# A change to a kernel

A Trainium2 kernel in Tile. Each change is traced through the code before it is run; then its result is given, and at the end why.

## The inputs

From the reference program:

~~~python
D_MODEL = 1024
BATCH = 1
SEQ = 256
DEPTH = 1
CONV_WIDTH = 512
CONV_KERNEL = 31
N_HEADS = 8
QK_NOPE_DIM = 64
QK_ROPE_DIM = 32
V_HEAD_DIM = 64
Q_LORA_RANK = 384
KV_LORA_RANK = 256
ROPE_THETA = 10000.0
Q_BLOCK = 128
QK_HEAD_DIM = QK_NOPE_DIM + QK_ROPE_DIM
MLA_WIDTH = N_HEADS * V_HEAD_DIM
D_FF = 2816
FFN_KERNEL = 3
N_BRANCHES = 2
NORM_EPS = 1e-6
IN_SPLITS = (2 * CONV_WIDTH, Q_LORA_RANK, KV_LORA_RANK, QK_ROPE_DIM, N_BRANCHES * D_MODEL)
D_IN = 2 * CONV_WIDTH + Q_LORA_RANK + KV_LORA_RANK + QK_ROPE_DIM + N_BRANCHES * D_MODEL
DEPTH_2 = 2
N_META = 16
N_MIXERS = 2
SB_HEADS = 16
SB_HEAD_DIM = D_MODEL // SB_HEADS
LRU_WIDTH = D_MODEL
LRU_BLOCKS = 8
LRU_BLOCK_DIM = LRU_WIDTH // LRU_BLOCKS
CONV_WIDTH_2 = 4
LRU_C = 8.0
D_FF_2 = 4 * D_MODEL
EPS = 1e-6
N_SB_LAYERS = (DEPTH_2 + 1) // 2
N_LRU_LAYERS = DEPTH_2 // 2
_drawn_inputs = setup_inputs
def setup_inputs(seed=0):
    out = dict(first_inputs(seed))
    for name, value in second_inputs(seed + 1).items():
        if name != "x":
            out[name + "_2"] = value
    return out
def setup_inputs(seed=0):
    import zlib
    import numpy as np
    out = dict(_drawn_inputs(seed))
    spreads = {}
    factors = {'norm1_g': 5.263,
     'conv_dw_b': 2.981,
     'conv_ln_g': 4.969,
     'conv_ln_b': 5.7,
     'b_conv_out': 3.214,
     'q_norm_g': 8.0,
     'kv_norm_g': 8.0,
     'norm2_g': 3.275,
     'ffn_dw_b': 3.198,
     'norm_mix_2': 3.075,
     'lru_conv_b_2': 24.9,
     'lru_b_rg_2': 124.831,
     'lru_b_ig_2': 29.64,
     'norm_final_2': 23.736,
     'norm_mlp_2': 4.487}
    for name, (base, spread) in spreads.items():
        noise = np.random.default_rng([zlib.crc32(name.encode()), seed]).standard_normal(out[name].shape)
        drawn = base * np.exp(spread * noise) if base else spread * noise
        out[name] = __import__('jax').numpy.asarray(drawn.astype(out[name].dtype))
    for name, factor in factors.items():
        out[name] = (out[name] * factor).astype(out[name].dtype)
    return out
~~~

## The kernel

This version passes the check below.

~~~python
from collections import deque
from contextlib import ExitStack
import numpy as np
import concourse.bass as bass
import concourse.tile as tile
from concourse import mybir
F32 = mybir.dt.float32
F32R = mybir.dt.float32r
I32 = mybir.dt.int32
AF = mybir.ActivationFunctionType
ALU = mybir.AluOpType
AX = mybir.AxisListType
EVERYWHERE = {AF.Identity, AF.Copy, AF.Square, AF.Abs, AF.Relu}
PSUM = bass.MemoryType.PSUM
P = 128
D = 1024
S = 256
NM = 16
T = S + NM
KD = D // P
EPS = 1e-6
UB = 16
HB = 8
N_RAW = 3
N_SPLIT = 6
LOOK = 4
GELU_AT = 4
Y_AT = {4: (0,), 5: (1, 2), 6: (3, 4, 5), 7: (6, 7)}
REC_GATES = {3: (0,), 4: (1,), 5: (2, 3), 6: (4,), 7: (5, 6)}
NATIVE = {"w_uq", "w_ukv", "w_g"}
NAT_GATES = (1, 5, 9, 13)
NB = (3, 3, 2, 1, 5, 14)
WARM = 5
HEADS = 8
FF = 2816
NFF = FF // P
SB_HEADS = 16
NH2 = 4096 // P
MLA_SCALE = 96.0 ** -0.5
NEG = -1e30
VEC = {}
_off = 0
for _n, _c in (("norm1_g", 8), ("conv_dw_w", 4 * 31), ("conv_dw_b", 4), ("conv_ln_g", 4),
               ("conv_ln_b", 4), ("b_conv_out", 8), ("q_norm_g", 3), ("kv_norm_g", 2),
               ("norm2_g", 8), ("ffn_dw_w", 3 * 44), ("ffn_dw_b", 44), ("norm_f_g", 8),
               ("mix0", 8), ("mix1", 8), ("mlp0", 8), ("mlp1", 8), ("lru_conv_w", 32),
               ("lru_conv_b", 8), ("lru_b_rg", 8), ("lru_b_ig", 8), ("lru_lambda", 8),
               ("norm_final", 8)):
    VEC[_n] = (_off, _c)
    _off += _c
NVEC = _off
CST = {}
_off = 0
for _n, _c in (("ident", 128), ("negtri", 128), ("comb", 128), ("mask", 432),
               ("freq", 1), ("phase", 1)):
    CST[_n] = (_off, _c)
    _off += _c
NCST = _off
def constants():
    c = np.zeros((P, NCST), np.float32)
    def put(name, a):
        o, n = CST[name]
        c[:, o:o + n] = a
    i = np.arange(P)
    put("ident", np.eye(P))
    put("negtri", -(i[:, None] >= i[None, :]).astype(np.float32))
    comb = np.zeros((P, P), np.float32)
    for r in range(64, 128):
        comb[r, 64 + (r % 32)] = 1.0
        comb[r, 96 + (r % 32)] = 1.0
    put("comb", comb)
    tri = np.where(i[:, None] >= i[None, :], NEG, 0.0)
    mask = np.zeros((P, 432))
    mask[:, 0:128] = tri
    mask[:, 272:400] = tri
    mask[:, 416:432] = tri[:, :16]
    put("mask", mask)
    inv = (1.0 / (np.float32(10000.0) ** (np.arange(0, 32, 2, dtype=np.float32) / np.float32(32)))).astype(np.float32)
    f = np.zeros(P, np.float32)
    ph = np.full(P, np.pi / 2, np.float32)
    for r in range(64, 128):
        f[r] = inv[r % 16]
    ph[96:112] = np.pi
    ph[112:128] = 0.0
    put("freq", f[:, None])
    put("phase", ph[:, None])
    return c
def cut(*sizes):
    edges = np.cumsum((0,) + sizes)
    assert edges[-1] == 8
    return [list(range(a, b)) for a, b in zip(edges, edges[1:])]
GROUPS = {
    "w_mla": cut(4, 1, 1, 1, 1), "w_co": cut(4, 1, 1, 1, 1), "w_out": cut(4, 1, 1, 1, 1),
    "w_down": cut(2, 1, 1, 1, 1, 1, 1), "sb_o": cut(5, 1, 1, 1), "down0": cut(2, 1, 1, 1, 1, 1, 1),
    "lru_out": cut(6, 1, 1), "down1": cut(2, 1, 1, 1, 1, 1, 1),
}
def weight_plan():
    plan = []
    def cols(name, c0, nk):
        for k in range(nk):
            plan.append((name, k, c0))
    def groups(name, nk):
        for ms in GROUPS[name]:
            for k in range(nk):
                for m in ms:
                    plan.append((name, k, m * P))
    for c in range(4):
        cols("w_a", (6 + 4 + c) * P, 8)
        cols("w_a", (6 + c) * P, 8)
    for m in range(6):
        cols("w_a", m * P, 8)
    for m in range(8):
        cols("w_uq", m * P, 3)
    for m in range(4):
        cols("w_ukv", m * P, 2)
    for k in range(2):
        for m in range(4):
            plan.append(("w_ukv", k, 512 + m * P))
    for m in range(16):
        cols("w_g" if m in NAT_GATES else "w_a", (14 + m) * P, 8)
    groups("w_mla", 4)
    groups("w_co", 4)
    groups("w_out", 8)
    for j in range(NFF):
        cols("w_up", j * P, 8)
        cols("w_up", FF + j * P, 8)
    groups("w_down", NFF)
    for p in range(8):
        for s in range(3):
            cols("sb_qkv", s * D + p * P, 8)
    groups("sb_o", 8)
    for m in range(NH2):
        cols("up0", m * P, 8)
    groups("down0", NH2)
    for m in range(8):
        cols("lru_in", D + m * P, 8)
    for m in range(8):
        cols("lru_in", m * P, 8)
    groups("lru_out", 8)
    for m in range(NH2):
        cols("up1", m * P, 8)
    groups("down1", NH2)
    return plan
PLAN = weight_plan()
NBLK = len(PLAN)
NU = (NBLK + UB - 1) // UB
class Stream:
    def __init__(self, nc, w_ap, raw_pool, split_pool):
        self.nc, self.w = nc, w_ap
        self.raw_pool, self.split_pool = raw_pool, split_pool
        self.raw, self.half, self.done = {}, {}, {}
        self.n_dma = self.n_half = self.pos = 0
        self.nhalf = (NBLK + HB - 1) // HB
    def dma(self):
        u = self.n_dma
        if u >= NU:
            return
        t = self.raw_pool.tile([P, UB * P], F32, tag="raw", name=f"raw{u}")
        n = min(UB, NBLK - u * UB) * P
        self.nc.sync.dma_start(out=t[:, :n], in_=self.w[u][:, :n])
        self.raw[u] = t
        self.done[u] = 0
        self.n_dma += 1
    def dma_first(self):
        t = self.raw[0] = self.raw_pool.tile([P, UB * P], F32, tag="raw", name="raw0")
        self.done[0] = 0
        self.n_dma = 1
        for o in range(0, UB * P, 512):
            self.nc.sync.dma_start(out=t[:, o:o + 512], in_=self.w[0][:, o:o + 512])
            yield
    def parts(self, h, src, n, step, what):
        hi, lo = self.half[h]
        for q in range(0, n, step):
            r = slice(q, q + step)
            if what & 1:
                self.nc.scalar.copy(out=hi[:, r], in_=src[:, r])
            if what & 2:
                self.nc.vector.tensor_tensor(out=lo[:, r], in0=src[:, r], in1=hi[:, r].bitcast(F32),
                                             op=ALU.subtract)
    def native(self, h):
        return PLAN[h * HB][0] in NATIVE
    def split(self):
        h = self.n_half
        if h >= self.nhalf or h - N_SPLIT >= self.pos // HB:
            return False
        per = UB // HB
        u = h // per
        while self.n_dma <= u:
            self.dma()
        n = min(HB, NBLK - h * HB) * P
        o = (h % per) * HB * P
        src = self.raw[u][:, o:o + n]
        if self.native(h):
            self.half[h] = (src, None)
        else:
            hi = self.split_pool.tile([P, HB * P], F32R, tag="wh", name=f"wh{h}")
            lo = self.split_pool.tile([P, HB * P], F32R, tag="wl", name=f"wl{h}")
            self.half[h] = (hi, lo)
            if h == 0:
                self.first = (src, n)
            else:
                self.parts(h, src, n, 512 if h < 2 else n, 3)
            self.done[u] += 1
        self.n_half += 1
        self.refill()
        return True
    def refill(self):
        per = UB // HB
        while self.raw:
            u = min(self.raw)
            if self.done[u] < min(per, self.nhalf - u * per):
                break
            del self.raw[u]
            self.dma()
    def ahead(self, look=LOOK):
        self.refill()
        while self.n_half < self.pos // HB + look:
            if not self.split():
                break
    def take(self, key, n=1):
        b = self.pos
        for i in range(n):
            assert PLAN[b + i] == key if n == 1 else PLAN[b + i][0] == key, (PLAN[b + i], key)
        h, o = divmod(b, HB)
        assert o + n <= HB
        while self.n_half <= h:
            assert self.split()
        hi, lo = self.half[h]
        self.pos += n
        if self.pos % HB == 0:
            del self.half[h]
            if lo is None:
                self.done[h // (UB // HB)] += 1
        r = slice(o * P, (o + n) * P)
        return hi[:, r], None if lo is None else lo[:, r]
def build(tc, wall, x_t, meta_t, pos, vec, cst, gw, out):
    nc = tc.nc
    ctx = ExitStack()
    with ctx:
        ctx.enter_context(tc.manual_schedule(engines={mybir.EngineType.PE, mybir.EngineType.SP}))
        enter = ctx.enter_context
        raw_pool = enter(tc.tile_pool(name="raw", bufs=N_RAW))
        split_pool = enter(tc.tile_pool(name="split", bufs=N_SPLIT))
        one = enter(tc.tile_pool(name="one", bufs=1))
        row = enter(tc.tile_pool(name="row", bufs=1))
        tmp = enter(tc.tile_pool(name="tmp", bufs=2))
        ps = enter(tc.tile_pool(name="ps", bufs=1, space=PSUM))
        bg = deque()
        def psum(tag, bufs):
            return ps.tile([P, 512], F32, tag="ps", bufs=8, name="ps_" + tag)
        def mm_tile():
            return psum("mm", 3)
        def t272(tag, bufs=2, dt=F32):
            return tmp.tile([P, T], dt, tag=tag, bufs=bufs, name=tag)
        vec_t = one.tile([P, NVEC], F32, name="vec_t")
        cst_t = one.tile([P, NCST], F32, name="cst_t")
        xres = one.tile([P, KD, T], F32, name="xres")
        w = Stream(nc, wall, raw_pool, split_pool)
        def v(name, i=0, n=1):
            o, _ = VEC[name]
            return vec_t[:, o + i:o + i + n]
        def c(name):
            o, n = CST[name]
            return cst_t[:, o:o + n]
        ident = c("ident")
        ones = one.tile([P, P], F32, name="ones")
        ident_r = one.tile([P, P], F32R, name="ident_r")
        nones_r = one.tile([P, P], F32R, name="nones_r")
        ntri_r = one.tile([P, P], F32R, name="ntri_r")
        mask_r = one.tile([P, 432], F32R, name="mask_r")
        def tables(name):
            i = nc.scalar.preload_act_table_set(name)
            tc.stamp_issue_order_token(i.ins, "tables")
        def act(out, in_, func, **kw):
            i = nc.scalar.activation(out=out, in_=in_, func=func, **kw)
            if func not in EVERYWHERE:
                tc.stamp_issue_order_token(i.ins, "tables")
            return i
        def operand(tag, n=KD):
            h = one.tile([P, n, T], F32R, tag=tag + "h", name=tag + "h")
            l = one.tile([P, n, T], F32R, tag=tag + "l", name=tag + "l")
            return h, l
        def split(src, hi, lo):
            nc.scalar.copy(out=hi, in_=src)
            nc.vector.tensor_tensor(out=lo, in0=src, in1=hi.bitcast(F32), op=ALU.subtract)
        def split_v(src, hi, lo):
            nc.vector.tensor_copy(hi, src)
            nc.vector.tensor_tensor(out=lo, in0=src, in1=hi.bitcast(F32), op=ALU.subtract)
        def split_g(src, g, hi, lo):
            act(out=hi, in_=src, func=AF.Identity, scale=g)
            nc.vector.scalar_tensor_tensor(out=lo, in0=src, scalar=g, in1=hi.bitcast(F32),
                                           op0=ALU.mult, op1=ALU.subtract)
        def split_c(src, k, hi, lo):
            act(out=hi, in_=src, func=AF.Identity, scale=k)
            nc.vector.scalar_tensor_tensor(out=lo, in0=src, scalar=k, in1=hi.bitcast(F32),
                                           op0=ALU.mult, op1=ALU.subtract)
        def tt(out_, a, b, op=ALU.mult):
            return nc.vector.tensor_tensor(out=out_, in0=a, in1=b, op=op)
        def stt(out_, a, s, b, op0, op1):
            return nc.vector.scalar_tensor_tensor(out=out_, in0=a, scalar=s, in1=b, op0=op0, op1=op1)
        def mm(out_, lhsT, rhs, start, stop):
            nc.tensor.matmul(out=out_, lhsT=lhsT, rhs=rhs, start=start, stop=stop,
                             skip_group_check=True)
        def product(out_, key, x, start, stop):
            wh, wl = w.take(key)
            if wl is None:
                mm(out_, wh, x, start, stop)
                return
            xh, xl = x
            mm(out_, wh, xh, start, False)
            mm(out_, wl, xh, False, False)
            mm(out_, wh, xl, False, stop)
        def linear(name, col, xs, nk, out_, n_bg=0, look=LOOK):
            w.ahead(look)
            for k in range(nk):
                product(out_, (name, k, col), xs(k), k == 0, k == nk - 1)
            w.ahead(look)
            for _ in range(min(n_bg, len(bg))):
                bg.popleft()()
        def linear_groups(name, xs, nk, n, each, between=None):
            for ms in GROUPS[name]:
                outs = {m: mm_tile() for m in ms}
                w.ahead()
                for k in range(nk):
                    if between:
                        between(ms[0], k)
                    for m in ms:
                        product(outs[m][:, :n], (name, k, m * P), xs(k), k == 0, k == nk - 1)
                    if k % 2:
                        w.ahead()
                w.ahead()
                for m in ms:
                    each(m, outs[m][:, :n])
        def sq_acc(acc, src, first, scale=1.0):
            n = src.shape[-1]
            if first:
                act(out=acc, in_=src, func=AF.Square, scale=scale)
                return
            s = t272("sq")
            act(out=s[:, :n], in_=src, func=AF.Square, scale=scale)
            tt(acc, acc, s[:, :n], ALU.add)
        def rsqrt_row(total, dst, n_feat, bias=None):
            bias = eps_t if bias is None else bias
            r = t272("rt", 1)
            n = dst.shape[-1]
            act(out=r[:, :n], in_=total, func=AF.Ln, scale=1.0 / n_feat, bias=bias)
            act(out=dst, in_=r[:, :n], func=AF.Exp, scale=-0.5)
            q = t272("sq")
            act(out=r[:, :n], in_=total, func=AF.Identity, scale=1.0 / n_feat, bias=bias)
            i = act(out=q[:, :n], in_=dst, func=AF.Square)
            tc.stamp_issue_order_token(i.ins, "tables")
            stt(q[:, :n], q[:, :n], -0.5, r[:, :n], ALU.mult, ALU.mult)
            stt(dst, q[:, :n], 1.5, dst, ALU.add, ALU.mult)
        def rms_row(acc, dst, n_feat):
            n = dst.shape[-1]
            t = psum("tr", 2)
            mm(t[:, :n], ones, acc, True, True)
            rsqrt_row(t[:, :n], dst, n_feat)
        eps_t = one.tile([P, 1], F32, name="eps_t")
        eps2_t = one.tile([P, 1], F32, name="eps2_t")
        eps_ones = one.tile([P, P], F32, name="eps_ones")
        pos_i = one.tile([P, S], I32, name="pos_i")
        R = NM
        rstd = t272("rstd", 1)
        ah, al = operand("A")
        with tc.manual_schedule(), tc.tile_pool(name="pro", bufs=1) as pro:
            nc.scalar.dma_start(out=vec_t[:, 0:8], in_=vec[:, 0:8])
            first = w.dma_first()
            for k in range(0, KD, 2):
                nc.sync.dma_start(out=xres[:, k:k + 2, R:], in_=x_t[:, k:k + 2, :])
                if k < 4:
                    next(first)
            nc.sync.dma_start(out=vec_t[:, 8:], in_=vec[:, 8:])
            for _ in first:
                pass
            w.dma()
            nc.sync.dma_start(out=cst_t, in_=cst)
            nc.sync.dma_start(out=pos_i, in_=pos)
            nc.sync.dma_start(out=xres[:, :, 0:R], in_=meta_t)
            w.dma()
            nc.vector.memset(ones, 1.0)
            nc.vector.memset(eps_t, EPS)
            nc.gpsimd.memset(eps2_t, EPS * EPS)
            nc.gpsimd.memset(eps_ones, EPS)
            warm_x = pro.tile([P, 512], F32, tag="warm", name="warm_x")
            nc.vector.memset(warm_x, 1.0)
            warm = psum("z", 2)
            for i in range(WARM):
                mm(warm, ones, warm_x, True, True)
            tables("natural_log_exp_and_others")
            sq = [pro.tile([P, 2, S], F32, tag="sq%d" % k, name="sq%d" % k) for k in range(4)]
            def x_split(k):
                split_g(xres[:, k, R:], v("norm1_g", k), ah[:, k, :S], al[:, k, :S])
            for k in range(2):
                x_split(k)
            w.split()
            w.parts(0, *w.first, 512, 3)
            for k in range(2, KD):
                x_split(k)
            w.split()
            for k in range(4):
                act(out=sq[k], in_=xres[:, 2 * k:2 * k + 2, R:], func=AF.Square)
            for k in range(1, 4):
                tt(sq[0], sq[0], sq[k], ALU.add)
            sq0 = t272("acc", 1)[:, :S]
            tt(sq0, sq[0][:, 0, :], sq[0][:, 1, :], ALU.add)
        nc.scalar.copy(out=ident_r, in_=ident)
        act(out=nones_r, in_=ones, func=AF.Identity, scale=-1.0)
        nc.scalar.copy(out=ntri_r, in_=c("negtri"))
        nc.scalar.copy(out=mask_r, in_=c("mask"))
        def xa(k):
            return ah[:, k, :S], al[:, k, :S]
        b1 = ExitStack()
        ph = b1.enter_context(tc.tile_pool(name="ph", bufs=1))
        def pt(shape, name, dt=F32, bufs=1):
            return ph.tile(shape, dt, tag=name, name=name, bufs=bufs)
        upad = pt([P, 4, S + 30], "upad")
        cacc = pt([P, 4, S], "cacc")
        t1 = pt([P, 8, S], "t1")
        t2 = pt([P, 8, S], "t2")
        qp = pt([P, HEADS, S], "qp")
        kp = pt([P, HEADS, S], "kp")
        vt = pt([P, 2, 512], "vt")
        cs = pt([P, S], "cs")
        qc = pt([P, 5, S], "qc")
        if not {"w_uq", "w_ukv"} <= NATIVE:
            qh = pt([P, 5, S], "qh", F32R)
            ql = pt([P, 5, S], "ql", F32R)
        whalf = pt([P, 4 * 31], "whalf")
        nc.gpsimd.memset(upad, 0.0)
        ang = pt([P, S], "csq")
        rnd = pt([P, S], "kvr")
        def rope_factors():
            nc.vector.tensor_copy(ang, pos_i)
            nc.vector.tensor_scalar(out=ang, in0=ang, scalar1=c("freq"), scalar2=None, op0=ALU.mult)
            nc.vector.tensor_scalar(out=rnd, in0=ang, scalar1=float(np.float32(1 / (2 * np.pi))),
                                    scalar2=12582912.0, op0=ALU.mult, op1=ALU.add)
            nc.vector.tensor_scalar(out=rnd, in0=rnd, scalar1=-12582912.0, scalar2=None, op0=ALU.add)
            c1 = 6.28125
            c2 = float(np.float32(np.floor((2 * np.pi - c1) * 2 ** 21) / 2 ** 21))
            c3 = float(np.float32(2 * np.pi - c1 - c2))
            for cc in (c1, c2, c3):
                stt(ang, rnd, -cc, ang, ALU.mult, ALU.add)
            nc.vector.tensor_scalar(out=ang, in0=ang, scalar1=c("phase"), scalar2=None, op0=ALU.add)
            nc.vector.tensor_scalar(out=rnd, in0=ang, scalar1=float(np.float32(np.pi)), scalar2=None,
                                    op0=ALU.is_gt)
            for cc in (c1, c2, c3):
                stt(ang, rnd, -cc, ang, ALU.mult, ALU.add)
            nc.vector.tensor_scalar(out=ang, in0=ang, scalar1=3.1415925, scalar2=-3.1415925,
                                    op0=ALU.min, op1=ALU.max)
            act(out=cs, in_=ang, func=AF.Sin)
        nc.vector.tensor_scalar(out=whalf, in0=v("conv_dw_w", 0, 124), scalar1=0.5, scalar2=None,
                                op0=ALU.mult)
        def paced(i):
            tc.stamp_issue_order_token(i.ins, "conv")
        def conv_tap(ch, j):
            wj = whalf[:, ch * 31 + j:ch * 31 + j + 1]
            if j == 0:
                act(out=cacc[:, ch, :], in_=upad[:, ch, 0:S], func=AF.Identity,
                                     scale=wj, bias=v("conv_dw_b", ch))
            else:
                paced(nc.vector.scalar_tensor_tensor(
                    out=cacc[:, ch, :], in0=upad[:, ch, j:j + S], scalar=wj, in1=cacc[:, ch, :],
                    op0=ALU.mult, op1=ALU.add))
        def glu(ch, tg, pv):
            stt(tg[:, :S], tg[:, :S], 1.0, pv[:, :S], ALU.add, ALU.mult)
            paced(tt(upad[:, ch, 15:15 + S], tg[:, :S], rstd[:, :S]))
            for j in range(31):
                bg.append(lambda ch=ch, j=j: conv_tap(ch, j))
        for ch in range(4):
            pg = mm_tile()
            linear("w_a", (10 + ch) * P, xa, 8, pg[:, :S], n_bg=NB[0])
            tg = t272("ta", 3)
            def gate(tg=tg, pg=pg):
                paced(tt(tg[:, :S], pg[:, :S], rstd[:, :S]))
                act(out=tg[:, :S], in_=tg[:, :S], func=AF.Tanh, scale=0.5)
            if ch == 1:
                t = psum("tr", 2)
                mm(t[:, :S], ones, sq0, True, True)
                rsqrt_row(t[:, :S], rstd[:, :S], D)
                tables("exp_and_others")
                held[2]()
                glu(0, held[0], held[1])
            if ch:
                gate()
            pv = mm_tile()
            linear("w_a", (6 + ch) * P, xa, 8, pv[:, :S], n_bg=NB[0])
            if ch == 0:
                held = (tg, pv, gate)
                continue
            glu(ch, tg, pv)
        tables("trig_and_small")
        rope_factors()
        tables("natural_log_exp_and_others")
        ssq = [psum("tr", 2), psum("tr", 2)]
        sqs = []
        def add_sq(m):
            mm(ssq[int(m >= 3)][:, :S], ones, sqs[m][:, :S], m in (0, 3), m in (2, 4))
        for m in range(5):
            p_ = mm_tile()
            linear("w_a", m * P, xa, 8, p_[:, :S], n_bg=NB[1])
            g = v("q_norm_g", m) if m < 3 else v("kv_norm_g", m - 3)
            act(out=qc[:, m, :], in_=p_[:, :S], func=AF.Identity, scale=g)
            s_ = pt([P, S], "sqq", bufs=3)
            act(out=s_, in_=p_[:, :S], func=AF.Square)
            if m < 3 and "w_uq" not in NATIVE:
                split(qc[:, m, :], qh[:, m, :], ql[:, m, :])
            if m > 1:
                add_sq(m - 2)
            sqs.append(s_)
        kr_p = mm_tile()
        linear("w_a", 5 * P, xa, 8, kr_p[:, :S], n_bg=NB[1])
        csr = pt([P, S], "csr")
        tt(csr, cs, rstd[:, :S])
        krp = pt([P, S], "krp")
        tt(krp, kr_p[:, :S], csr)
        add_sq(3)
        add_sq(4)
        csq = pt([P, S], "csq")
        kvr = pt([P, S], "kvr")
        for t, n, dst in ((ssq[0], 384, csq), (ssq[1], 256, kvr)):
            q = t272("xn")
            tt(q[:, :S], t[:, :S], rstd[:, :S])
            tt(q[:, :S], q[:, :S], rstd[:, :S])
            rsqrt_row(q[:, :S], dst, n)
        tt(csq, csq, csr)
        tt(kvr, kvr, rstd[:, :S])
        for m in range(3, 5):
            tt(qc[:, m, :], qc[:, m, :], kvr)
            if "w_ukv" not in NATIVE:
                split(qc[:, m, :], qh[:, m, :], ql[:, m, :])
        def xq(k):
            return qc[:, k, :] if "w_uq" in NATIVE else (qh[:, k, :], ql[:, k, :])
        def xkv(k):
            return qc[:, 3 + k, :] if "w_ukv" in NATIVE else (qh[:, 3 + k, :], ql[:, 3 + k, :])
        tables("exp_and_others")
        for h in range(HEADS):
            p_ = mm_tile()
            linear("w_uq", h * P, xq, 3, p_[:, :S], n_bg=NB[2])
            paced(stt(qp[:, h, :], p_[:, :S], MLA_SCALE, csq, ALU.mult, ALU.mult))
        kr2 = psum("tr", 2)
        mm(kr2[:, :S], c("comb"), krp, True, True)
        nc.scalar.copy(out=kp[64:128, :, :], in_=kr2[64:128, None, :S].to_broadcast([64, HEADS, S]))
        for m in range(4):
            p_ = mm_tile()
            linear("w_ukv", m * P, xkv, 2, p_[:, :S], n_bg=NB[3])
            nc.scalar.copy(out=kp[0:64, 2 * m, :], in_=p_[0:64, :S])
            nc.scalar.copy(out=kp[0:64, 2 * m + 1, :], in_=p_[64:128, :S])
        pv2 = [mm_tile(), mm_tile()]
        for k in range(2):
            wh, wl = w.take("w_ukv", 4)
            for a in range(2):
                ra = slice(a * P, (a + 1) * P)
                if wl is None:
                    mm(pv2[a], xkv(k)[:, ra], wh, k == 0, k == 1)
                    continue
                xh, xl = xkv(k)
                mm(pv2[a], xh[:, ra], wh, k == 0, False)
                mm(pv2[a], xh[:, ra], wl, False, False)
                mm(pv2[a], xl[:, ra], wh, False, k == 1)
        for a in range(2):
            nc.scalar.copy(out=vt[:, a, :], in_=pv2[a])
        if "w_mla" in NATIVE:
            ob = pt([P, 4, S], "ob")
        else:
            bh, bl = pt([P, 4, S], "bh", F32R), pt([P, 4, S], "bl", F32R)
        small = {}
        def scores(i):
            h, a = divmod(i, 2)
            z = psum("z", 2)
            mm(z[:, :S], qp[:, h, a * P:(a + 1) * P], kp[:, h, :], True, True)
            nmx = tmp.tile([P, 1], F32, tag="nmx", name="nmx", bufs=2)
            nc.vector.tensor_reduce(out=nmx, in_=z[:, :S], axis=AX.X, op=ALU.max, negate=True)
            sm = tmp.tile([P, 1], F32, tag="sm", name="sm", bufs=2)
            rs = tmp.tile([P, 1], F32, tag="rs", name="rs", bufs=2)
            e = t272("ta", 3)
            act(out=e[:, :S], in_=z[:, :S], func=AF.Exp, bias=nmx, accum_out=sm)
            nc.vector.reciprocal(out=rs, in_=sm)
            act(out=e[:, :S], in_=e[:, :S], func=AF.Identity, scale=rs)
            return e
        def transposes(i, e):
            h, a = divmod(i, 2)
            tr = psum("tr", 2)
            for kc in range(2):
                nc.tensor.transpose(tr[:, kc * P:(kc + 1) * P], e[:, kc * P:(kc + 1) * P], ident)
            if a == 0:
                small["pT"] = pt([P, 2, S], "pT", bufs=2)
            nc.scalar.copy(out=small["pT"][:, :, a * P:(a + 1) * P],
                           in_=tr[:, :S].rearrange("p (c q) -> p c q", c=2))
        def pv_mla(h, pT):
            hp, e = divmod(h, 2)
            if e == 0:
                small["o"] = psum("o", 1)
            o = small["o"]
            for kc in range(2):
                mm(o[64 * e:64 * e + 64, :S], vt[:, kc, h * 64:(h + 1) * 64], pT[:, kc, :],
                   kc == 0, kc == 1)
            if e == 1:
                if "w_mla" in NATIVE:
                    nc.scalar.copy(out=ob[:, hp, :], in_=o[:, :S])
                else:
                    split(o[:, :S], bh[:, hp, :], bl[:, hp, :])
        usq = pt([P, 4, S + 30], "upad")[:, :, 0:S]
        def ln_mean():
            t = psum("tr", 2)
            for k in range(4):
                mm(t[:, :S], ones, cacc[:, k, :], k == 0, k == 3)
            mu = t272("mu", 1)
            act(out=mu[:, :S], in_=t[:, :S], func=AF.Identity, scale=1.0 / 512)
            tt(cacc, cacc, mu[:, None, :S].to_broadcast([P, 4, S]), ALU.subtract)
            act(out=usq, in_=cacc, func=AF.Square)
        def ln_rest():
            t = psum("tr", 2)
            for k in range(4):
                mm(t[:, :S], ones, usq[:, k, :], k == 0, k == 3)
            tables("natural_log_exp_and_others")
            r = t272("mu", 1)
            rsqrt_row(t[:, :S], r[:, :S], 512)
            tt(cacc, cacc, r[:, None, :S].to_broadcast([P, 4, S]))
            tables("silu_and_others")
            for k in range(4):
                act(out=cacc[:, k, :], in_=cacc[:, k, :], func=AF.Silu,
                    scale=v("conv_ln_g", k), bias=v("conv_ln_b", k))
            if "w_co" not in NATIVE:
                for k in range(4):
                    split(cacc[:, k, :], uh[:, k, :], ul[:, k, :])
        es, pts = {}, {}
        if NAT_GATES:
            xg0, xg1 = pt([P, 5, S], "qh"), pt([P, 5, S], "ql")
            xg = [xg0[:, i, :] for i in range(4)] + [xg1[:, i, :] for i in range(4)]
            for k in range(KD):
                act(out=xg[k], in_=xres[:, k, R:], func=AF.Identity, scale=v("norm1_g", k))
        for i in range(18):
            if i < 16:
                es[i] = scores(i)
            if 1 <= i <= 16:
                transposes(i - 1, es.pop(i - 1))
                if i % 2 == 0:
                    pts[i // 2 - 1] = small["pT"]
            if i < 16:
                p_ = mm_tile()
                if i in NAT_GATES:
                    linear("w_g", (14 + i) * P, lambda k: xg[k], 8, p_[:, :S], n_bg=NB[4])
                else:
                    linear("w_a", (14 + i) * P, xa, 8, p_[:, :S], n_bg=NB[4])
                dst = t1[:, i, :] if i < 8 else t2[:, i - 8, :]
                paced(tt(dst, p_[:, :S], rstd[:, :S]))
                act(out=dst, in_=dst, func=AF.Tanh, scale=0.5)
            if i >= 3 and i % 2 == 1:
                h = (i - 3) // 2
                pv_mla(h, pts.pop(h))
            if i == NB[5]:
                while bg:
                    bg.popleft()()
                ln_mean()
            if i == 16:
                uh, ul = pt([P, 5, S], "qh", F32R), pt([P, 5, S], "ql", F32R)
                ln_rest()
        mh, ml = ph.tile([P, 8, S], F32R, tag="kp", name="mh"), ph.tile([P, 8, S], F32R, tag="qp", name="ml")
        def mla_each(m, p_):
            stt(t2[:, m, :], t2[:, m, :], 1.0, p_, ALU.add, ALU.mult)
        def co_each(m, p_):
            y = t272("xn")
            act(out=y[:, :S], in_=p_, func=AF.Identity, bias=v("b_conv_out", m))
            stt(y[:, :S], t1[:, m, :], 1.0, y[:, :S], ALU.add, ALU.mult)
            tt(t2[:, m, :], t2[:, m, :], y[:, :S], ALU.add)
            split_c(t2[:, m, :], 0.5, mh[:, m, :], ml[:, m, :])
        def out_each(m, p_):
            tt(xres[:, m, R:], xres[:, m, R:], p_, ALU.add)
            split_g(xres[:, m, R:], v("norm2_g", m), ah[:, m, :S], al[:, m, :S])
            sq_acc(acc[:, :S], xres[:, m, R:], m == 0)
        linear_groups("w_mla", (lambda k: ob[:, k, :]) if "w_mla" in NATIVE
                      else (lambda k: (bh[:, k, :], bl[:, k, :])), 4, S, mla_each)
        linear_groups("w_co", (lambda k: cacc[:, k, :]) if "w_co" in NATIVE
                      else (lambda k: (uh[:, k, :], ul[:, k, :])), 4, S, co_each)
        acc = t272("acc", 1)
        ah, al = operand("A")
        linear_groups("w_out", lambda k: (mh[:, k, :], ml[:, k, :]), 8, S, out_each)
        b1.close()
        tables("natural_log_exp_and_others")
        rstd = t272("rstd", 1)
        b2 = ExitStack()
        ph = b2.enter_context(tc.tile_pool(name="ph2", bufs=1))
        hh, hl = pt([P, NFF, S], "hh", F32R), pt([P, NFF, S], "hl", F32R)
        for j in range(NFF):
            ts_ = []
            for half in range(2):
                i = half * NFF + j
                p_ = mm_tile()
                linear("w_up", i * P, xa, 8, p_[:, :S])
                if i == 0:
                    rms_row(acc[:, :S], rstd[:, :S], D)
                    tables("silu_and_others")
                q = t272("xn")
                tt(q[:, :S], p_[:, :S], rstd[:, :S])
                t = t272("tb" if half else "ta", 2 if half else 3)
                act(out=t[:, :S], in_=q[:, :S], func=AF.Identity,
                    scale=v("ffn_dw_w", 44 + i), bias=v("ffn_dw_b", i))
                stt(t[:, 1:S], q[:, 0:S - 1], v("ffn_dw_w", i), t[:, 1:S], ALU.mult, ALU.add)
                stt(t[:, 0:S - 1], q[:, 1:S], v("ffn_dw_w", 88 + i), t[:, 0:S - 1], ALU.mult, ALU.add)
                ts_.append(t)
                if half == 0:
                    act(out=t[:, :S], in_=t[:, :S], func=AF.Silu)
            tt(ts_[0][:, :S], ts_[0][:, :S], ts_[1][:, :S])
            split(ts_[0][:, :S], hh[:, j, :S], hl[:, j, :S])
        gg = one.tile([P, 8], F32, name="gg")
        tt(gg, v("norm_f_g", 0, 8), v("mix0", 0, 8))
        ah, al = operand("A")
        acc1 = t272("acc", 1)
        nc.gpsimd.memset(acc1[:, :R], 8.0 * (1.0 - EPS))
        acc2 = t272("acc2", 1)
        for m in range(8):
            split_g(xres[:, m, :R], v("mix0", m), ah[:, m, :R], al[:, m, :R])
            s = t272("sq")
            if m == 0:
                act(out=acc2[:, :R], in_=xres[:, m, :R], func=AF.Square)
            else:
                act(out=s[:, :R], in_=xres[:, m, :R], func=AF.Square)
                tt(acc2[:, :R], acc2[:, :R], s[:, :R], ALU.add)
        def ffn_each(m, p_):
            xm = xres[:, m, R:]
            tt(xm, xm, p_, ALU.add)
            split_g(xm, gg[:, m:m + 1], ah[:, m, R:], al[:, m, R:])
            sq_acc(acc1[:, R:], xm, m == 0)
            sq_acc(acc2[:, R:], xm, m == 0, scale=v("norm_f_g", m))
        linear_groups("w_down", lambda k: (hh[:, k, :S], hl[:, k, :S]), NFF, S, ffn_each)
        b2.close()
        tables("natural_log_exp_and_others")
        r1 = row.tile([P, T], F32, tag="r1", name="r1")
        fac = row.tile([P, T], F32, tag="fac", name="fac")
        def first_rows():
            t = psum("tr", 2)
            mm(t[:, :T], ones, acc2, True, False)
            mm(t[:, :T], eps_ones, acc1, False, True)
            rsqrt_row(t[:, :T], fac, D, bias=eps2_t)
            t = psum("tr", 2)
            mm(t[:, :S], ones, acc1[:, R:], True, True)
            rsqrt_row(t[:, :S], r1[:, R:], D)
        for m in range(8):
            bg.append(lambda m=m: stt(xres[:, m, R:], xres[:, m, R:], v("norm_f_g", m), r1[:, R:],
                                      ALU.mult, ALU.mult))
        b3 = ExitStack()
        ph = b3.enter_context(tc.tile_pool(name="ph3", bufs=1))
        bh, bl = pt([P, KD, T], "bh", F32R), pt([P, KD, T], "bl", F32R)
        def xat(k):
            return ah[:, k, :], al[:, k, :]
        NZ = 432
        st = {}
        def proj(s, p):
            p_ = mm_tile()
            linear("sb_qkv", s * D + p * P, xat, 8, p_[:, :T], n_bg=1 if p else 0)
            if s == p == 0:
                first_rows()
            if s == 0:
                q = pt([P, T], "q", bufs=2)
                stt(q, p_[:, :T], 0.125, fac, ALU.mult, ALU.mult)
            else:
                q = pt([P, 384], "kv%d" % s, bufs=2)
                nc.gpsimd.memset(q[:, T:], 0.0)
                tt(q[:, :T], p_[:, :T], fac)
            st[s, p] = q
        def stage_z(p):
            q, k = st.pop((0, p)), st.pop((1, p))
            for e in range(2):
                r = slice(64 * e, 64 * e + 64)
                z = psum("z", 2)
                mm(z[:, 0:T], k[r, 0:128], q[r, :], True, False)
                mm(z[:, T:T + 144], k[r, 128:256], q[r, 128:T], False, False)
                mm(z[:, T + 144:NZ], k[r, 256:384], q[r, 256:T], False, False)
                mm(z[:, :NZ], ident_r, mask_r, False, False)
                ab = pt([P, NZ], "ab", bufs=2)
                act(out=ab, in_=z[:, :NZ], func=AF.Abs)
                act(out=ab, in_=ab, func=AF.Exp, scale=-1.0)
                act(out=ab, in_=ab, func=AF.Ln, bias=1.0)
                stt(ab, z[:, :NZ], 0.0, ab, ALU.max, ALU.add)
                sh = pt([P, NZ], "sh", F32R, bufs=2)
                sl = pt([P, NZ], "sl", F32R, bufs=2)
                split_v(ab, sh, sl)
                st["z", 2 * p + e] = (z, sh, sl)
        def stage_a(p):
            vT = st.pop((2, p))
            tr = psum("tr", 2)
            for kc in range(3):
                nc.tensor.transpose(tr[:, kc * P:(kc + 1) * P], vT[:, kc * P:(kc + 1) * P], ident)
            vv = pt([P, 3, P], "vv", bufs=2)
            nc.vector.tensor_copy(vv, tr[:, :384].rearrange("p (c d) -> p c d", c=3))
            st["v", p] = vv
            for e in range(2):
                z, sh, sl = st.pop(("z", 2 * p + e))
                for s_ in (sh, sl):
                    mm(z[:, :NZ], ntri_r, s_, False, False)
                    mm(z[:, 128:T], nones_r, s_[:, T:T + 144], False, False)
                    mm(z[:, 224:512].rearrange("p (g c) -> p g c", c=144)[:, :, 32:48], nones_r,
                       s_[:, None, T + 144:NZ].to_broadcast([P, 2, 16]), False, s_ is sl)
                wt = pt([P, NZ], "wt", bufs=4)
                act(out=wt, in_=z[:, :NZ], func=AF.Exp)
                st["w", 2 * p + e] = wt
        def stage_o(p):
            vv = st.pop(("v", p))
            o = psum("o", 1)
            for e in range(2):
                wt = st.pop(("w", 2 * p + e))
                rr = slice(64 * e, 64 * e + 64)
                mm(o[rr, :T], vv[:, 0, rr], wt[:, 0:T], True, False)
                mm(o[rr, 128:T], vv[:, 1, rr], wt[:, T:T + 144], False, False)
                mm(o[rr, 256:T], vv[:, 2, rr], wt[:, T + 144:NZ], False, True)
            split(o[:, :T], bh[:, p, :], bl[:, p, :])
        for p in range(8):
            proj(0, p)
            if p >= 1:
                stage_z(p - 1)
            if p >= 2:
                stage_o(p - 2)
            proj(1, p)
            proj(2, p)
            if p >= 1:
                stage_a(p - 1)
        stage_z(7)
        stage_o(6)
        ah, al = operand("A")
        acc = t272("acc", 1)
        def residual(m, p_, g, n0=0):
            xm = xres[:, m, n0:]
            tt(xm, xm, p_[:, :T - n0], ALU.add)
            split_g(xm, g, ah[:, m, n0:], al[:, m, n0:])
            sq_acc(acc[:, n0:], xm, m == 0)
        def last_heads(m, k):
            if m == 0 and k == 2:
                stage_a(7)
            if m == 0 and k == 6:
                stage_o(7)
        linear_groups("sb_o", lambda k: (bh[:, k, :], bl[:, k, :]), 8, T,
                      lambda m, p_: residual(m, p_, v("mlp0", m)), last_heads)
        b3.close()
        def mlp(tag, n0, g_next, last=False):
            nonlocal ah, al, acc, ph
            stk = ExitStack()
            ph = stk.enter_context(tc.tile_pool(name="ph" + tag, bufs=1))
            hh, hl = pt([P, NH2, T], "hh", F32R), pt([P, NH2, T], "hl", F32R)
            r2 = row.tile([P, T], F32, tag="r2", name="r2")
            def row_fn():
                t = psum("tr", 2)
                n = T - n0
                mm(t[:, :n], ones, acc[:, n0:], True, True)
                s = t272("rt", 1)
                nc.vector.tensor_scalar(out=s[:, :n], in0=t[:, :n], scalar1=1.0 / D, scalar2=EPS,
                                        op0=ALU.mult, op1=ALU.add)
                nc.vector.reciprocal(out=r2[:, n0:], in_=s[:, :n])
            n = T - n0
            for m in range(NH2):
                p_ = mm_tile()
                linear("up" + tag, m * P, lambda k: (ah[:, k, n0:], al[:, k, n0:]), 8, p_[:, :n])
                if m == 0:
                    row_fn()
                r = t272("ta", 3)
                act(out=r[:, :n], in_=p_[:, :n], func=AF.Relu)
                s = t272("tb")
                act(out=s[:, :n], in_=r[:, :n], func=AF.Square)
                split(s[:, :n], hh[:, m, :n], hl[:, m, :n])
            if not last:
                ah, al = operand("A")
            else:
                tables("sqrt_and_others")
                total = psum("tr", 2)
                outs = [psum("z", 2) for _ in range(4)]
            acc = t272("acc", 1)
            def each(m, p_):
                y = t272("xn")
                tt(y[:, :n], p_, r2[:, n0:])
                if not last:
                    residual(m, y, v(g_next, m), n0)
                    return
                xm = xres[:, m, n0:]
                tt(xm, xm, y[:, :n], ALU.add)
                gx = gxs[m] = t272("ta", 3)
                if m < 7:
                    sq_acc(acc[:, n0:], xm, m == 0)
                    act(out=gx[:, :n], in_=xm, func=AF.Identity, scale=v("norm_final", m))
                    return
                sq = t272("sq")
                act(out=sq[:, :n], in_=xm, func=AF.Square)
                nc.vector.tensor_scalar(out=gx[:, :n], in0=xm, scalar1=v("norm_final", m), scalar2=None,
                                        op0=ALU.mult)
                for i in sorted(gxs)[:-1]:
                    finish(i, outs)
                for a in range(2):
                    mm(total[:, a:a + 1], acc[:, n0 + a * P:n0 + (a + 1) * P], ones[:, 0:1], a == 0, False)
                for a in range(2):
                    mm(total[:, a:a + 1], sq[:, a * P:(a + 1) * P], ones[:, 0:1], False, a == 1)
            def done(m, k):
                if last and k == 10:
                    for i in sorted(gxs):
                        finish(i, outs)
            linear_groups("down" + tag, lambda k: (hh[:, k, :n], hl[:, k, :n]), NH2, n, each, done)
            stk.close()
            if last:
                fin = enter(tc.tile_pool(name="fin", bufs=1))
                rs = tmp.tile([P, 2], F32, tag="rs2", name="rs2", bufs=1)
                act(out=rs, in_=total[:, 0:2], func=AF.Sqrt, scale=1.0 / D, bias=eps_t)
                finish(7, outs)
                nc.vector.reciprocal(out=rs, in_=rs)
                for a in range(2):
                    for e in range(2):
                        o = fin.tile([P, 512], F32, tag="out", name="out_t", bufs=4)
                        src = outs[2 * a + e]
                        if e:
                            act(out=o, in_=src, func=AF.Identity, scale=rs[:, a:a + 1])
                        else:
                            nc.vector.tensor_scalar(out=o, in0=src, scalar1=rs[:, a:a + 1], scalar2=None,
                                                    op0=ALU.mult)
                        eng = nc.scalar if e else nc.sync
                        eng.dma_start(out=out[a * P:(a + 1) * P, e * 512:(e + 1) * 512], in_=o)
        gxs = {}
        def finish(m, outs):
            gx = gxs.pop(m)
            for a in range(2):
                o = outs[2 * a + m // 4]
                nc.tensor.transpose(o[:, (m % 4) * P:(m % 4 + 1) * P], gx[:, a * P:(a + 1) * P], ident)
        lam8 = one.tile([P, 8], F32, name="lam8")
        lam16 = one.tile([P, 8], F32, name="lam16")
        l1, l2, l3 = (one.tile([P, 8], F32, name="l%d" % i) for i in range(3))
        act(out=l1, in_=v("lru_lambda", 0, 8), func=AF.Abs)
        act(out=l1, in_=l1, func=AF.Exp, scale=-1.0)
        nc.vector.tensor_scalar(out=l2, in0=l1, scalar1=2.0, scalar2=None, op0=ALU.add)
        nc.vector.reciprocal(out=l2, in_=l2)
        tt(l1, l1, l2)
        tt(l2, l1, l1)
        nc.vector.memset(l3, 1.0 / 17)
        for d in (15, 13, 11, 9, 7, 5, 3, 1):
            tt(l3, l3, l2)
            nc.vector.tensor_scalar(out=l3, in0=l3, scalar1=1.0 / d, scalar2=None, op0=ALU.add)
        tt(l3, l3, l1)
        nc.vector.tensor_scalar(out=l2, in0=v("lru_lambda", 0, 8), scalar1=-1.0, scalar2=0.0,
                                op0=ALU.mult, op1=ALU.max)
        stt(l3, l3, 2.0, l2, ALU.mult, ALU.add)
        nc.vector.tensor_scalar(out=lam8, in0=l3, scalar1=-4.0, scalar2=None, op0=ALU.mult)
        nc.vector.tensor_scalar(out=lam16, in0=l3, scalar1=-8.0, scalar2=None, op0=ALU.mult)
        mlp("0", 0, "mix1")
        b4 = ExitStack()
        ph = b4.enter_context(tc.tile_pool(name="ph4", bufs=1))
        fac = row.tile([P, T], F32, tag="fac", name="fac")
        gw_t = pt([P, 8, 2, P], "gw_t")
        nc.gpsimd.dma_start(out=gw_t, in_=gw)
        th = pt([P, 8, T], "th")
        iu = pt([P, 8, T], "iu")
        gt = pt([P, 8, S], "gt")
        qd = pt([P, 8, T], "qd")
        us = {}
        def rec(m):
            p_ = mm_tile()
            linear("lru_in", D + m * P, xat2, 8, p_[:, :T])
            if m == 0:
                rms_row(acc, fac, D)
            rp = pt([P, T + 3], "rp", bufs=2)
            nc.gpsimd.memset(rp[:, 0:3], 0.0)
            tt(rp[:, 3:], p_[:, :T], fac)
            u = pt([P, T], "u", bufs=5)
            act(out=u, in_=rp[:, 3:], func=AF.Identity,
                                 scale=v("lru_conv_w", 24 + m), bias=v("lru_conv_b", m))
            for j in range(3):
                stt(u, rp[:, j:j + T], v("lru_conv_w", 8 * j + m), u, ALU.mult, ALU.add)
            us[m] = u
        def xat2(k):
            return ah[:, k, :], al[:, k, :]
        def gates(m):
            u = us.pop(m)
            res = []
            for e, b in enumerate(("lru_b_rg", "lru_b_ig")):
                z = psum("z", 2)
                mm(z[:, :T], gw_t[:, m, e, :], u, True, True)
                g = t272("tb") if e else qd[:, m, :]
                act(out=g, in_=z[:, :T], func=AF.Sigmoid, bias=v(b, m))
                res.append(g)
            r, i_ = res
            act(out=th[:, m, :], in_=r, func=AF.Tanh, scale=lam8[:, m:m + 1])
            tt(iu[:, m, :], i_, u)
        def gate_in(m):
            p_ = mm_tile()
            linear("lru_in", m * P, lambda k: (ah[:, k, R:], al[:, k, R:]), 8, p_[:, :S])
            tt(gt[:, m, :], p_[:, :S], fac[:, R:])
        for m in range(8):
            rec(m)
            if m == 0:
                tables("sigmoid_and_others")
            for i in REC_GATES.get(m, ()):
                gates(i)
        bh, bl = pt([P, KD, S], "bh", F32R), pt([P, KD, S], "bl", F32R)
        def decay(m):
            act(out=qd[:, m, :], in_=qd[:, m, :], func=AF.Exp, scale=lam16[:, m:m + 1])
        def scan(m):
            stt(th[:, m, :], qd[:, m, :], 1.0, th[:, m, :], ALU.add, ALU.mult)
            tt(iu[:, m, :], iu[:, m, :], th[:, m, :])
            nc.vector.tensor_tensor_scan(out=iu[:, m, :], data0=qd[:, m, :], data1=iu[:, m, :],
                                         initial=0.0, op0=ALU.mult, op1=ALU.add)
        def gelu(m):
            act(out=gt[:, m, :], in_=gt[:, m, :], func=AF.Gelu_apprx_tanh)
        for m in range(8):
            gate_in(m)
            if m == 0:
                gates(7)
            if m == 1:
                tables("sqrt_and_others")
                act(out=th, in_=th, func=AF.Sqrt, scale=-1.0)
                tables("exp_and_others")
                for i in range(8):
                    decay(i)
                    scan(i)
            if m == GELU_AT:
                tables("gelu_apprx_tanh_and_others")
                for i in range(m):
                    gelu(i)
            if m >= GELU_AT:
                gelu(m)
            for i in Y_AT.get(m, ()):
                tt(gt[:, i, :], gt[:, i, :], iu[:, i, R:])
                split(gt[:, i, :], bh[:, i, :], bl[:, i, :])
        tables("natural_log_exp_and_others")
        ah, al = operand("A")
        acc = t272("acc", 1)
        linear_groups("lru_out", lambda k: (bh[:, k, :], bl[:, k, :]), 8, S,
                      lambda m, p_: residual(m, p_, v("mlp1", m), R))
        b4.close()
        mlp("1", R, None, last=True)
        assert w.pos == NBLK
def kernel(**inputs):
    import concourse.bacc as _bacc
    import concourse.tile as _tile
    from concourse.bass_utils import run_bass_kernel_spmd as _run
    a = {k: np.asarray(x) for k, x in inputs.items()}
    w_in = a["w_in"][0]
    kr = w_in[:, 1664:1696]
    ks = np.concatenate([kr[:, 16:], kr[:, :16]], axis=1)
    uq = a["w_uq"][0].reshape(384, HEADS, 96)
    ukv = a["w_ukv"][0].reshape(256, HEADS, 128)
    mats = {
        "w_a": np.concatenate([w_in[:, 1024:1664], kr, ks, kr, ks, w_in[:, :1024], w_in[:, 1696:]], axis=1),
        "w_g": None,
        "w_uq": np.concatenate([uq, uq[:, :, 80:96], uq[:, :, 64:80]], axis=2).reshape(384, 1024),
        "w_ukv": np.concatenate([ukv[:, :, :64].reshape(256, 512), ukv[:, :, 64:].reshape(256, 512)], axis=1),
        "w_mla": a["w_mla_out"][0], "w_co": a["w_conv_out"][0], "w_out": a["w_out"][0],
        "w_up": a["w_ffn_up"][0], "w_down": a["w_ffn_down"][0],
        "sb_qkv": a["sb_w_qkv_2"][0], "sb_o": a["sb_w_o_2"][0],
        "up0": a["mlp_w_up_2"][0], "down0": a["mlp_w_down_2"][0],
        "up1": a["mlp_w_up_2"][1], "down1": a["mlp_w_down_2"][1],
        "lru_in": a["lru_w_in_2"][0], "lru_out": a["lru_w_out_2"][0],
    }
    mats["w_g"] = mats["w_a"]
    wall = np.zeros((NU, P, UB * P), np.float32)
    for i, (name, k, col) in enumerate(PLAN):
        u, o = divmod(i, UB)
        wall[u, :, o * P:(o + 1) * P] = mats[name][k * P:(k + 1) * P, col:col + P]
    vecs = np.zeros((P, NVEC), np.float32)
    def put(name, arr):
        o, n = VEC[name]
        vecs[:, o:o + n] = arr.reshape(n, P).T
    put("conv_dw_w", a["conv_dw_w"][0].reshape(31, 4, P).transpose(1, 0, 2))
    for n in ("norm1_g", "conv_dw_b", "conv_ln_g", "conv_ln_b", "b_conv_out", "q_norm_g", "kv_norm_g",
              "norm2_g", "ffn_dw_w", "ffn_dw_b", "norm_f_g"):
        put(n, a[n])
    for i in range(2):
        put("mix%d" % i, a["norm_mix_2"][i])
        put("mlp%d" % i, a["norm_mlp_2"][i])
    for n in ("lru_conv_w", "lru_conv_b", "lru_b_rg", "lru_b_ig", "lru_lambda", "norm_final"):
        put(n, a[n + "_2"])
    arrays = {
        "wall": wall,
        "x_t": np.ascontiguousarray(a["x"][0].T.reshape(KD, P, S).transpose(1, 0, 2)),
        "meta_t": np.ascontiguousarray(a["meta_tokens_2"].T.reshape(KD, P, NM).transpose(1, 0, 2)),
        "pos": np.ascontiguousarray(np.broadcast_to(a["positions"].reshape(1, S), (P, S))),
        "vec": vecs,
        "cst": constants(),
        "gw": np.ascontiguousarray(np.stack([a["lru_w_rg_2"][0], a["lru_w_ig_2"][0]]).transpose(2, 1, 0, 3)),
    }
    nc = _bacc.Bacc("TRN2", target_bir_lowering=False, num_devices=1)
    args = [nc.dram_tensor(n, x.shape, mybir.dt.from_np(x.dtype), kind="ExternalInput").ap()
            for n, x in arrays.items()]
    o = nc.dram_tensor("out_t", (S, D), F32, kind="ExternalOutput").ap()
    with _tile.TileContext(nc) as tc:
        build(tc, *args, o)
    r = _run(nc, [arrays], core_ids=[0])
    return np.ascontiguousarray(r.results[0]["out_t"]).reshape(1, S, D)
~~~

## The check

Each version is built for the chip and then run in the instruction-level simulator with its race detector on. The run must end, and the outputs must be finite and agree with the reference within bounds. A version can fail by a data race, a semaphore race, a deadlock, NaN or inf, wrong values, a read of memory that it has not written, or a refusal by the build. The simulator fills memory that was never written with NaN and refuses most reads of bytes that still belong to an earlier tile. Tile gives a tile its slot at its first write; tiles of one tag take their slots in the order in which the code first writes them, while other ready work may be reordered; a deadlock over slots is found when the kernel is built. The race detector takes semaphore waits and drains, with what follows from them, as order. Queue order serves between TensorE's matmuls and transposes, except in the row-tile case below; on another engine it does not order a compute instruction's write after an earlier compute instruction's read, whatever the distance. It also counts as data races, when nothing orders them, two engines on one PSUM bank and 32-partition quadrant, reads included; two matmuls from different row tiles of one tiling mode into one bank and quadrant; and two Pool instructions in which different Q7 cores both read or both write the same 16 partitions, the cores being counted from each operand's start partition. A wait on an engine's compute instruction covers its earlier compute instructions. Most reads of SBUF or PSUM bytes last written under another tensor's name are refused, padding included.

## Change 1, to the kernel above

~~~diff
--- before.py
+++ after.py
@@ -31,6 +31,7 @@
 NAT_GATES = (1, 5, 9, 13)
 NB = (3, 3, 2, 1, 5, 14)
 WARM = 5
+AHEAD = 1
 HEADS = 8
 FF = 2816
 NFF = FF // P
@@ -630,9 +631,11 @@
             xg = [xg0[:, i, :] for i in range(4)] + [xg1[:, i, :] for i in range(4)]
             for k in range(KD):
                 act(out=xg[k], in_=xres[:, k, R:], func=AF.Identity, scale=v("norm1_g", k))
+        for i in range(AHEAD):
+            es[i] = scores(i)
         for i in range(18):
-            if i < 16:
-                es[i] = scores(i)
+            if i + AHEAD < 16:
+                es[i + AHEAD] = scores(i + AHEAD)
             if 1 <= i <= 16:
                 transposes(i - 1, es.pop(i - 1))
                 if i % 2 == 0:
@@ -766,7 +769,7 @@
                 z = psum("z", 2)
                 mm(z[:, 0:T], k[r, 0:128], q[r, :], True, False)
                 mm(z[:, T:T + 144], k[r, 128:256], q[r, 128:T], False, False)
-                mm(z[:, T + 144:NZ], k[r, 256:384], q[r, 256:T], False, False)
+                mm(z[0:NM, T + 144:NZ], k[r, 256:T], q[r, 256:T], False, False)
                 mm(z[:, :NZ], ident_r, mask_r, False, False)
                 ab = pt([P, NZ], "ab", bufs=2)
                 act(out=ab, in_=z[:, :NZ], func=AF.Abs)
~~~

### Trace

1. The hunks.
- Hunk 1 adds the constant `AHEAD = 1`.
- Hunk 2 issues `scores(0)` before the loop and `scores(i + 1)` in trip i. It touches tag "ta" (`e`, 3 slots), "nmx", "sm", "rs" (2 slots each), PSUM tag "ps" (8 slots) and the keys of `es`.
- Hunk 3 narrows the third matmul of `stage_z` to `z[0:16, 416:432]`, with `k[r, 256:272]` as the stationary operand. It touches PSUM tile `z` and the "kv1" tile.

2. Keys of `es`. The prologue makes es[0]. Trip 0 makes es[1] and pops nothing. Trip 1 makes es[2], then pops es[0]. Trip 14 makes es[15] and pops es[13]. Trip 15 makes nothing and pops es[14]; trip 16 pops es[15]. Every pop finds its key, and `transposes` runs in the same trips with the same arguments, so `pts` and `pv_mla` are unaffected.

3. Do three "ta" slots suffice? In trip i, e(i-1), e(i) and e(i+1) are live: three tiles. e(i+1) needs the slot of e(i-2), whose last reader is the pair of transposes in trip i-1, earlier in the code. In trip 2, e3 takes e0's slot after `transposes(0, ...)` of trip 1. No other "ta" tile is made in the loop: `ln_mean` uses "mu", `ln_rest` uses "mu", "rt", "sq". The earlier `tg` tiles are last read in `glu`. The count is exactly met.

4. "nmx", "sm", "rs" are written and last read inside one `scores` call, so two slots still rotate. `qp` and `kp` are fully written before the prologue, and the `exp_and_others` load precedes it. Exp and Tanh both belong to that set; the last Exp is now in trip 14, before the loads in `ln_rest` at trip 16.

5. PSUM slots with TensorE in program order. `z` is freed by the Exp into `e`, which needs the release of step 3, satisfied by earlier TensorE work. Per trip there is one `z`, one `tr`, one `p_`, and `o` lives from trip 3 to 5, 7 to 9 and so on. Between the first write of `o` in trip 3 and its last read in trip 5 come six tiles (z, tr, p twice), seven with `o`, within 8. In trip 14 `ln_mean` adds its tile while the `o` of trip 11 has closed in trip 13; the last `o` opens in trip 15 and closes in trip 17, with tr, p and the `ln_rest` tile fewer than six. Correction: heads run h = (i-3)/2, so `o` opens in trips 3, 7, 11, 15 and closes in 5, 9, 13, 17, which agrees with those figures. No cycle forms.

6. Hunk 3, shapes. `k[r, 256:272]` is [64, 16], `q[r, 256:T]` is [64, 16], the output is 16 partitions by 16 columns from partition 0. Its k columns are written by `tt(q[:, :T], p_[:, :T], fac)`. The operands start at partition 0 or 64, and each e has its own `z` tile, so the two row halves use different banks.

7. What does `z[16:128, 416:432]` hold when the mask matmul arrives? The first matmul has start set and writes columns 0:272 on 128 partitions. The Trainium skill, page "PSUM — Partial Sum Buffer", states that such a matmul clears the written-bits of the whole bank on the quadrants it writes, and leaves the data. The second matmul sets bits for columns 272:416. The third, with M = 16, writes partitions 0 to 15 of columns 416:432.

8. Partitions 32 to 127 of those columns keep clear bits. `mm(z[:, :NZ], ident_r, mask_r, False, False)` overwrites them with `tri[:, :16]`, which is NEG for every row ≥ 16. That part is sound.

9. Partitions 16 to 31. The same page states that on trn2 a matmul write sets the bit per 32-partition quadrant and column, so inactive partitions of a written quadrant get the bit set with the data untouched, and a later matmul without the start flag accumulates onto stale data. The mask matmul therefore adds NEG to the old bytes of `z[16:32, 416:432]`. No instruction writes those bytes under `ps_z` first; before the change the zero columns from `memset(q[:, T:], 0.0)` produced zeros there. The bytes belong to an earlier tile in that bank: `warm`, `pv2` or an earlier `z` reach column 416, and other banks were never written there.

10. Weighing. Hunk 2 closes on slot counts. Hunk 3 makes the mask matmul accumulate onto PSUM bytes this tile never wrote, at p = 0, e = 0, on every schedule. Finite stale values would vanish under NEG, and NaN fill would spread through Abs, but the accumulate itself consumes foreign or unwritten bytes first. The forecast is a refusal of that access.

Verdict before the run: it reads memory that it has not written, or goes out of bounds (chance of passing: 36 in 100).

### Result

The version read memory that it had not written, or went out of bounds.

~~~text
RuntimeError: Attempt to read data for psum tensor ps_z_4875 (id: 171) accessed memory that's partially uninitialized
~~~

## Trying a fix

Step 9 found it: `ps_z_4875` is `z` in `stage_z`, and its partitions 16 to 31, columns 416:432, stay unwritten before the mask product accumulates. The repair must write every partition before accumulation; starting with the full-width mask does so and keeps the 16-row product.

~~~diff
--- before.py
+++ after.py
@@ -768,8 +768,8 @@
                 r = slice(64 * e, 64 * e + 64)
                 z = psum("z", 2)
-                mm(z[:, 0:T], k[r, 0:128], q[r, :], True, False)
+                mm(z[:, :NZ], ident_r, mask_r, True, False)
+                mm(z[:, 0:T], k[r, 0:128], q[r, :], False, False)
                 mm(z[:, T:T + 144], k[r, 128:256], q[r, 128:T], False, False)
                 mm(z[0:NM, T + 144:NZ], k[r, 256:T], q[r, 256:T], False, False)
-                mm(z[:, :NZ], ident_r, mask_r, False, False)
                 ab = pt([P, NZ], "ab", bufs=2)
                 act(out=ab, in_=z[:, :NZ], func=AF.Abs)
~~~

The mask product with start set writes all 128 partitions of columns 0:432, so each later product adds onto written words. Rows 16 to 127 of columns 416:432 keep NEG, whose weights become zero. Adding to a zero mask leaves scores unchanged. No tile or slot is added. The remaining risk is a race across row tiles, but within one `z` the three score products share one row start; the mask uses all 128 rows, as before. Chance of passing: 88 in 100.

The patched version passed the check.

The passing run confirms that writing the mask first leaves no unwritten read; the patched version was not run on a chip. It cures the fault, keeps both parts of the change and adds no matmul. The cause's "must write every partition before accumulation" is too strong: partitions 32 to 127 had clear bits and were overwritten, so only partitions 16 to 31 needed it. No run tested `AHEAD = 1` alone.

## Why change 1 failed

The deciding rule is in the Trainium skill, page "PSUM — Partial Sum Buffer": on trn2 a matmul sets the written-bit per 32-partition quadrant and column, also on rows it does not write. Before the change `k[r, 256:384]`, with its zero padding, wrote all 128 partitions.

On a chip the add would take stale bank data. Finite values far below 1e30 would be swamped by `NEG`; a stale NaN, infinity or huge positive value would not be (not run).

The trace in hindsight. The forecast was right, and steps 7 and 9 decided it. One detail of step 5 is false: no `p_` is made after the last `o` opens, since trips 16 and 17 run no `linear`, and only one `tr` and the `ln_rest` tile come before that `o` closes; the bound of fewer than six still holds. The patched version keeps `AHEAD = 1` and passes, so no deadlock over slots arises there. Of the earlier tiles that step 9 lists, a `z` that reaches column 416 does not yet exist at p = 0, e = 0.

To carry over. When a matmul in an accumulation group is narrowed to an output whose partition count is not a multiple of 32, check whether a later matmul without the start flag covers the rest of that quadrant in the same columns. Those elements must have been written by this tile first.
